# A change to a kernel

A Trainium2 kernel in Tile. Each change is traced through the code before it is run; then its result is given, and at the end why.

## The inputs

From the reference program:

~~~python
D_MODEL = 1024
BATCH = 1
SEQ = 256
DEPTH = 2
GRID_W = 64
CTX_LEN = 256
RWKV_HEADS = 8
RWKV_HEAD_DIM = 64
RWKV_WIDTH = RWKV_HEADS * RWKV_HEAD_DIM
DECAY_LORA = 64
AAA_LORA = 64
GN_EPS = 64e-5
NA_HEADS = 8
NA_HEAD_DIM = 64
NA_WIDTH = NA_HEADS * NA_HEAD_DIM
NA_WIN_R = 8
NA_WIN_C = 16
DIFF_HEADS = 4
DIFF_QK_DIM = 64
DIFF_V_DIM = 2 * DIFF_QK_DIM
DIFF_WIDTH = DIFF_HEADS * DIFF_V_DIM
Q_BLOCK = 128
ROPE_THETA = 10000.0
SUBLN_EPS = 1e-5
N_BRANCH = 3
BRANCH_WIDTH = 512
RMS_EPS = 1e-6
NEG_INF = -1e30
RWKV_SHIFT_WIDTH = 3 * RWKV_WIDTH + 2 * DECAY_LORA + 2 * AAA_LORA
DIFF_QKV_WIDTH = 2 * (DIFF_HEADS * 2 * DIFF_QK_DIM) + DIFF_WIDTH
IN_SIZES = (RWKV_SHIFT_WIDTH, RWKV_WIDTH,
            3 * NA_WIDTH, NA_WIDTH,
            DIFF_QKV_WIDTH, DIFF_WIDTH,
            N_BRANCH * D_MODEL)
D_IN = sum(IN_SIZES)
kernel_name = "hybrid_rwkv7_natten_diffattn_parallel_block"
_drawn_inputs = setup_inputs
def setup_inputs(seed: int = 0) -> dict:
    key = jax.random.key(seed)
    ks = jax.random.split(key, 26)
    f32 = jnp.float32
    D, L = D_MODEL, DEPTH
    nrm = lambda k, shape, s: jax.random.normal(k, shape, f32) * s
    return {
        "x": nrm(ks[0], (BATCH, SEQ, D), 1.0),
        "c": nrm(ks[1], (BATCH, D), 1.0),
        "ctx": nrm(ks[2], (BATCH, CTX_LEN, D), 1.0),
        "c_ctx": nrm(ks[3], (D,), 1.0),
        "w_mod": nrm(ks[4], (L, D, 3 * D), 0.5 * D ** -0.5),
        "b_mod": nrm(ks[5], (L, 3 * D), 0.02),
        "g_pre": 1.0 + nrm(ks[6], (L, D), 0.05),
        "g_post": 1.0 + nrm(ks[7], (L, D), 0.05),
        "w_in": nrm(ks[8], (L, D, D_IN), D ** -0.5),
        "shift_mu": jax.random.uniform(ks[9], (L, 2, RWKV_SHIFT_WIDTH), f32, 0.0, 0.5),
        "k_k": 0.85 + nrm(ks[10], (L, RWKV_WIDTH), 0.05),
        "k_a": 1.0 + nrm(ks[11], (L, RWKV_WIDTH), 0.05),
        "r_k": nrm(ks[12], (L, RWKV_HEADS, RWKV_HEAD_DIM), 0.1),
        "w0": jax.random.uniform(ks[13], (L, 2, RWKV_WIDTH), f32, -6.0, -1.0),
        "w_up": nrm(ks[14], (L, 2, DECAY_LORA, RWKV_WIDTH), 0.1),
        "a0": nrm(ks[15], (L, 2, RWKV_WIDTH), 0.1),
        "a_up": nrm(ks[16], (L, 2, AAA_LORA, RWKV_WIDTH), 0.5 * AAA_LORA ** -0.5),
        "ln_x_g": 1.0 + nrm(ks[17], (L, RWKV_WIDTH), 0.05),
        "ln_x_b": nrm(ks[18], (L, RWKV_WIDTH), 0.02),
        "rpb": nrm(ks[19], (L, NA_HEADS, 2 * NA_WIN_R - 1, 2 * NA_WIN_C - 1), 0.1),
        "lam_q": nrm(ks[20], (L, 2, DIFF_QK_DIM), 0.1),
        "lam_k": nrm(ks[21], (L, 2, DIFF_QK_DIM), 0.1),
        "diff_subln": 1.0 + nrm(ks[22], (L, DIFF_V_DIM), 0.05),
        "w_branch": nrm(ks[23], (L, N_BRANCH, BRANCH_WIDTH, D), BRANCH_WIDTH ** -0.5),
        "w_out": nrm(ks[24], (L, D, D), D ** -0.5),
    }
def setup_inputs(seed=0):
    import zlib
    import numpy as np
    out = dict(_drawn_inputs(seed))
    spreads = {}
    factors = {'g_post': 2.711,
     'a0': 4.408,
     'ln_x_g': 3.565,
     'ln_x_b': 8.0,
     'rpb': 41.576,
     'lam_k': 4.978,
     'diff_subln': 5.38}
    for name, (base, spread) in spreads.items():
        noise = np.random.default_rng([zlib.crc32(name.encode()), seed]).standard_normal(out[name].shape)
        drawn = base * np.exp(spread * noise) if base else spread * noise
        out[name] = __import__('jax').numpy.asarray(drawn.astype(out[name].dtype))
    for name, factor in factors.items():
        out[name] = (out[name] * factor).astype(out[name].dtype)
    return out
~~~

## The kernel

This version passes the check below. Parts that the changes do not touch are left out, as marked.

~~~python
import math
from contextlib import ExitStack
import numpy as np
import concourse.bass as bass
import concourse.tile as tile
from concourse import mybir
from concourse._compat import with_exitstack
F32 = mybir.dt.float32
F32R = mybir.dt.float32r
I32 = mybir.dt.int32
AF = mybir.ActivationFunctionType
ALU = mybir.AluOpType
AX = mybir.AxisListType
PSUM = bass.MemoryType.PSUM
DRAM = bass.MemoryType.DRAM
L = 2
NX = 256
T = 512
GN_EPS = 64e-5
SUBLN_EPS = 1e-5
RMS_EPS = 1e-6
NEG = -1e30
DECAY = math.exp(-0.5)
PCOL = {}
# ... lines 25 to 29 left out
NPC = _n
CCOL = {}
# ... lines 32 to 36 left out
NCC = _n
def _constants():
    p = np.arange(128)
    c = np.zeros((128, NCC), np.float32)
    def put(name, a):
        c[:, CCOL[name][0]:CCOL[name][1]] = a
# ... lines 43 to 49 left out
    tok = np.arange(NX)
    inv = np.float32(10000.0) ** (-np.arange(0, 32, 2, dtype=np.float32) / np.float32(32))
    ar = (tok // 64).astype(np.float32)[:, None] * inv
    ac = (tok % 64).astype(np.float32)[:, None] * inv
    ang = np.concatenate([ar, ar, ac, ac], -1).T
    rot = np.zeros((128, 128), np.float32)
# ... lines 56 to 62 left out
    cs = np.concatenate([np.tile(np.cos(ang), (2, 1)), np.tile(np.sin(ang), (2, 1))], 1)
    return c, cs
def _layout(x, c, ctx, c_ctx, w_mod, b_mod, g_pre, g_post, w_in, shift_mu, k_k, k_a, r_k,
            w0, w_up, a0, a_up, ln_x_g, ln_x_b, rpb, lam_q, lam_k, diff_subln, w_branch, w_out):
    A = np.asarray
    out = {}
    out["xt"] = np.concatenate([A(x)[0], A(ctx)[0]], 0)
    out["cv"] = np.stack([A(c)[0], A(c_ctx)], -1).reshape(8, 128, 2).transpose(1, 0, 2)
    def chunks(w, kc, nc_):
        l, r, cc = w.shape
        return w.reshape(l, r // (128 * kc), kc, 128, cc // nc_, nc_).transpose(0, 4, 1, 3, 2, 5)
# ... lines 74 to 76 left out
    out["wg"] = wm[:, :, :, 2].reshape(L, 8, 128, 2, 2, 256).transpose(0, 1, 3, 2, 4, 5)
    out["wi"] = chunks(A(w_in), 2, 256)
    wb = A(w_branch).reshape(L, 3, 2, 2, 128, 4, 256).transpose(0, 1, 5, 2, 4, 3, 6)
    out["wb"] = wb
    out["wo"] = chunks(A(w_out), 2, 256)
    def col(a):
        a = A(a).reshape(L, -1)
        return a.reshape(L, -1, 128).transpose(0, 2, 1)
# ... lines 85 to 90 left out
    b2 = np.broadcast_to(b2, (L, 2, 2, 32, 4, 128)).reshape(L, 128, 512)
    wide = lambda a: np.broadcast_to(a.reshape(L, 4, 1, 256), (L, 4, 32, 256)).reshape(L, 128, 256)
    out["rows"] = np.concatenate([b2, wide(bm[:, 2]), wide(A(g_post))], 2)
    out["lam"] = np.broadcast_to(
        np.concatenate([A(lam_q).reshape(L, 1, 128), A(lam_k).reshape(L, 1, 128)], 2), (L, 128, 256))
    twice = lambda w: np.concatenate([A(w).reshape(L, 2, 64, 2, 256).transpose(0, 3, 2, 1, 4)] * 2, 2)
    out["wup"], out["aup"] = twice(w_up), twice(a_up)
    ci = np.arange(64)
    cs = np.clip(ci - 8, 0, 48)
    ok = (ci[None] >= cs[:, None]) & (ci[None] < cs[:, None] + 16)
    ri = np.arange(4)
    dr = ri[None] - ri[:, None] + 7
    dc = np.clip(ci[None] - ci[:, None], -15, 15) + 15
    g = A(rpb)[:, :, dr[:, None, :, None], dc[None, :, None, :]]
    g = np.where(ok[None, None, None, :, None, :], g, np.float32(NEG))
    out["nb"] = g.reshape(L, 4, 2, 2, 128, 256).transpose(0, 3, 1, 4, 2, 5)
    out["cst"], out["cos"] = _constants()
    return {k: np.ascontiguousarray(v, dtype=np.float32) for k, v in out.items()}
NSLOT = 52
class K:
    def __init__(self, tc, io, out):
        self.tc, self.nc, self.io, self.out = tc, tc.nc, io, out
        self.n = 0
        self.have = {}
        self.in_order = False
        self.yl = [dict(inv=(59.8, 32.75), qq=(6, 9.66), step=(6, 6), na=(2.5, 1.19), diff=(0.8, 2.9),
                        A=(0, 0), B=(0, 4), G=(0, 0), C=(5.6, 7.2)),
                   dict(inv=(25.5, 54), qq=(6, 6.9), step=(6, 6), na=(0, 2.3), diff=(4.72, 8.12),
                        A=(0, 0), B=(0, 0), G=(0, 0), C=(8, 8))]
    def count(self):
        self.n += 1
        return self.n
    def slot(self, shape=(128, 512), dt=F32):
        self.n += 1
        return self.slab.tile(list(shape), dt, tag="k", name=f"k{self.n}")
    def small(self, w, dt=F32):
        self.n += 1
        return self.smp.tile([128, w], dt, tag=f"s{w}", bufs={1: 16, 8: 8}.get(w, 5), name=f"s{self.n}")
    def ps(self, tag, shape=(128, 512)):
        self.n += 1
        return self.psp.tile(list(shape), F32, tag=tag, bufs=self.psb.get(tag, 2), name=f"{tag}{self.n}")
    def act(self, out, in_, func=AF.Copy, **kw):
        return self.nc.scalar.activation(out=out, in_=in_, func=func, **kw)
    def dma(self, eng, out, in_):
        return eng.dma_start(out=out, in_=in_)
    def mset(self, eng, ap, v):
        return eng.memset(ap, v)
    def rcp(self, out, in_):
        return self.nc.vector.reciprocal(out=out, in_=in_)
    def cp(self, out, in_):
        return self.nc.vector.tensor_copy(out, in_)
    def red(self, out, in_, op, **kw):
        return self.nc.vector.tensor_reduce(out=out, in_=in_, axis=AX.X, op=op, **kw)
    def vtr(self, out, in_):
        return self.nc.vector.transpose(out=out, in_=in_)
    def tt(self, out, a, b, op, eng=None):
        return (eng or self.nc.vector).tensor_tensor(out=out, in0=a, in1=b, op=op)
    def ts(self, out, a, s1, s2=None, op0=ALU.mult, op1=None, eng=None):
        kw = dict(op1=op1) if op1 is not None else {}
        return (eng or self.nc.vector).tensor_scalar(out=out, in0=a, scalar1=s1, scalar2=s2, op0=op0, **kw)
    def stt(self, out, a, s, b, op0, op1):
        return self.nc.vector.scalar_tensor_tensor(out=out, in0=a, scalar=s, in1=b, op0=op0, op1=op1)
    def mm(self, out, lhsT, rhs, start=True, stop=True):
        return self.nc.tensor.matmul(out, lhsT=lhsT, rhs=rhs, start=start, stop=stop)
    def tr(self, out, in_):
        k = in_.shape[0]
        return self.nc.tensor.transpose(out, in_, self.ident[0:k, 0:k])
    def rsqrt(self, v, n, scale, eps, op=ALU.add, rows=128):
        a, b, y, t = (self.small(n) for _ in range(4))
        self.ts(a, v, scale, eps, ALU.mult, op)
        self.ts(y.bitcast(I32), a.bitcast(I32), -0.5, float(0x5F3759DF), ALU.mult, ALU.add)
        self.ts(b, a, -0.5 * 0.375 ** 3)
        self.tt(t, y, y, ALU.mult)
        self.tt(t, t, a, ALU.mult)
        self.stt(t, t, -10.0 / 3.0, t, ALU.add, ALU.mult)
        self.stt(y, t, 5.0, y, ALU.add, ALU.mult)
        self.tt(t, y, y, ALU.mult)
        self.tt(t, t, b, ALU.mult)
        self.stt(y, t, 1.5 * 0.375, y, ALU.add, ALU.mult)
        return y
    def chunk(self, ap, slab=False):
        self.n += 1
        w = self.slot() if slab else self.wr.tile([128, 512], F32, tag="wr", name=f"wr{self.n}")
        ins = self.dma(self.nc.sync, w, ap.rearrange("p a b -> p (a b)"))
        if self.in_order:
            self.tc.keep_in_program_order(ins)
        return w
    def split(self, ap):
        w = self.chunk(ap)
        h = self.wh.tile([128, 512], F32R, tag="wh", name=f"wh{self.n}")
        lo = self.wl.tile([128, 512], F32R, tag="wl", name=f"wl{self.n}")
        self.act(h, w)
        self.tt(lo, w, h.bitcast(F32), ALU.subtract)
        return (h.rearrange("p (a b) -> p a b", a=2), lo.rearrange("p (a b) -> p a b", a=2))
    def split_act(self, src, dhi, dlo, scale=None):
        if scale is None:
            self.act(dhi, src)
            self.tt(dlo, src, dhi.bitcast(F32), ALU.subtract)
        else:
            self.act(dhi, src, scale=scale)
            self.stt(dlo, src, scale, dhi.bitcast(F32), ALU.mult, ALU.subtract)
    def mm3(self, out, lh, rh, start, stop):
        self.mm(out, lh[0], rh[0], start, False)
        self.mm(out, lh[0], rh[1], False, False)
        self.mm(out, lh[1], rh[0], False, stop)
    def z_part(self, w, kh, p, j, c0, n):
        for k in range(2):
            kk = 2 * kh + k
            self.mm3(p[j], [a[:, k, 128 * j:128 * j + 128] for a in w],
                     [h[kk][:, c0:c0 + n] for h in self.h], kk == 0, kk == 7)
    def skewed(self, l, c, part, us):
        w = []
        for kh in range(4):
            w.append(self.split(self.io["wi"][l, c, kh]))
            part(w[kh], kh, 0)
            if kh:
                part(w[kh - 1], kh - 1, 1)
            if kh < 3:
                yield us
        part(w[3], 3, 1)
    def z_pair(self, l, c, c0, n):
        p = [self.ps("z", (128, n)) for _ in range(2)]
        yield from self.skewed(l, c, lambda w, kh, j: self.z_part(w, kh, p, j, c0, n), n * 0.0051)
        return p
    def z_tok(self, l, c, dst, off):
        p = [self.ps("z", (128, 2, 256)) for _ in range(2)]
        def part(w, kh, j):
            for t in range(2):
                for k in range(2):
                    kk = 2 * kh + k
                    c0 = 256 * j + 128 * t
                    self.mm3(p[j][:, t, :], [h[kk][:, c0:c0 + 128] for h in self.h],
                             [a[:, k, :] for a in w], kk == 0 and t == 0, kk == 7 and t == 1)
        yield from self.skewed(l, c, part, 2.6)
        for t in range(2):
            o = self.gs.tile([128, 2, 256], F32, tag="gs", name=f"gs{self.count()}_{t}")
            self.act(o, p[t])
            self.dma(self.nc.sync, dst[:, 2 * t:2 * t + 2, off:off + 256], o)
        yield 2.6
    def z_feat(self, l, c, n, dst, scale=1.0):
        p = yield from self.z_pair(l, c, 0, n)
        ts, store = self.stages(n)
        for j in range(2):
            self.act(ts[j], p[j], scale=scale)
        store(dst[:, :, :n])
        yield n * 0.0102
    def params(self, l):
        pc = self.par.tile([128, NPC], F32, tag="pc", bufs=2, name=f"pc{l}")
        self.dma(self.nc.gpsimd, pc, self.io["pc"][l])
        P = {k: pc[:, a:b] for k, (a, b) in PCOL.items()}
        P["dv"] = self.par.tile([128, 64], F32, tag="dv", bufs=2, name=f"dv{l}")
        return P
    def derived(self, l, P):
        d = P["dv"]
        late = self.tc.keep_in_program_order
        P["mu1"] = d[:, 0:14]
        late(self.tt(P["mu1"], P["mup"], P["mun"], ALU.add))
        late(self.ts(P["mu1"], P["mu1"], -1.0, 1.0, ALU.mult, ALU.add))
        P["kkh"] = d[:, 14:18]
        late(self.ts(P["kkh"], P["kk"], 0.5))
        P["ka2"] = d[:, 18:22]
        late(self.ts(P["ka2"], P["ka"], 0.5))
        P["ka1"] = d[:, 22:26]
        late(self.ts(P["ka1"], P["ka"], -0.5, 1.0, ALU.mult, ALU.add))
        P["a0h"] = d[:, 26:34]
        late(self.ts(P["a0h"], P["a0"], 0.5))
        P["w0h"] = d[:, 39:47]
        late(self.ts(P["w0h"], P["w0"], 0.5))
        li = 0.8 - 0.6 * math.exp(-0.3 * l)
        P["sub"] = d[:, 34:35]
        late(self.ts(P["sub"], P["subln"], 1.0 - li))
        lam = self.stage(256)
        self.dma(self.nc.gpsimd, lam, self.io["lam"][l])
        pr = lam[:, 0:128].rearrange("p (a b) -> p a b", a=2)
        late(self.tt(pr, pr, lam[:, 128:256].rearrange("p (a b) -> p a b", a=2), ALU.mult))
        e = d[:, 36:38]
        late(self.red(e, pr, ALU.add))
        self.act(e, e, AF.Exp)
        P["nlam"] = d[:, 38:39]
        late(self.tt(P["nlam"], d[:, 37:38], d[:, 36:37], ALU.subtract))
        late(self.ts(P["nlam"], P["nlam"], -li, None, ALU.add))
    def cvec(self):
        c = self.const.tile([128, 8, 2], F32, tag="cv", name="cv")
        th = self.const.tile([128, 8, 2], F32, tag="cvt", name="cvt")
        self.cs = self.const.tile([128, 8, 16, 2], F32, tag="cs", name="cs")
        self.dma(self.nc.sync, c, self.io["cv"])
        self.act(th, c, AF.Tanh, scale=0.5)
        self.stt(th, th, 1.0, c, ALU.add, ALU.mult)
        self.ts(self.cs, th.rearrange("p k (o s) -> p k o s", o=1).to_broadcast([128, 8, 16, 2]), 0.5)
    def mod_load(self, l, ws, n):
        for i in range(len(ws), min(n, 32)):
            ws.append(self.chunk(self.io["wm"][l, i // 8, i % 8], True))
    def mod_rows(self, l, P, ws):
        rows = self.slot()
        self.dma(self.nc.gpsimd, rows, self.io["rows"][l, :, 0:512])
        mp = self.ps("y", (128, 4, 128))
        A = self.par.tile([128, 2, 4, 2], F32, tag="mA", bufs=2, name=f"mA{l}")
        B = self.par.tile([128, 2, 4, 2], F32, tag="mB", bufs=2, name=f"mB{l}")
        gp = P["gpre"].rearrange("p (g q) -> p g q", q=2)
        P["A"], P["B"] = A.rearrange("p s g q -> p s (g q)"), B.rearrange("p s g q -> p s (g q)")
        for g in range(4):
            for k in range(8):
                for i in range(4):
                    ins = self.mm(mp[32 * i:32 * i + 32, g, :], self.cs[:, k].rearrange("p a b -> p (a b)"),
                                  ws[8 * g + k][:, 128 * i:128 * i + 128], k == 0, k == 7)
                    if l and g == k == i == 0:
                        self.tc.keep_in_program_order(ins)
                yield 0.3
            row = rows[:, 128 * g:128 * g + 128]
            self.tt(row, mp[:, g], row, ALU.add)
            tq = self.ps("z", (128, 2, 2, 32))
            self.tr(tq.rearrange("p a b c -> p (a b c)"), row)
            for s in range(2):
                self.stt(A[:, s, g], tq[:, 1, :, s], 1.0, gp[:, g], ALU.add, ALU.mult)
                self.act(B[:, s, g], tq[:, 0, :, s])
            self.have["mod", l, g] = True
            yield 0
    def mod_gate(self, l, P):
        mp = self.ps("y", (128, 256))
        for k in range(8):
            ws = [self.chunk(self.io["wg"][l, k, i]) for i in range(2)]
            for g in range(4):
                self.mm(mp[32 * g:32 * g + 32, :], self.cs[:, k].rearrange("p a b -> p (a b)"),
                        ws[g // 2][:, 256 * (g % 2):256 * (g % 2) + 256], k == 0, k == 7)
            yield 0.5
        row = self.stage(512)
        self.dma(self.nc.gpsimd, row, self.io["rows"][l, :, 512:1024])
        gt = self.par.tile([128, 256], F32, tag="gt", bufs=2, name=f"gt{l}")
        self.tt(gt, mp, row[:, 0:256], ALU.add)
        self.tt(gt, gt, row[:, 256:512], ALU.mult)
        for s in range(2):
            self.dma(self.nc.sync, self.td[l][:, s, :], gt[s:128:32, :])
    def gate_rows(self, l, s):
        G = [self.slot((128, 2, 256)) for _ in range(2)]
        for half in range(2):
            self.dma(self.nc.gpsimd, G[half],
                     self.td[l][2 * half:2 * half + 2, s, :].partition_broadcast(128))
        return [g.rearrange("p a b -> p (a b)") for g in G]
    def norm_rows(self, xs, inplace=False):
        ss = self.small(4)
        for t in range(2):
            for j in range(2):
                junk = self.stage(512)
                self.act(junk, xs[t][j], AF.Square, accum_out=ss[:, 2 * t + j:2 * t + j + 1])
        s2 = self.small(2)
        self.red(s2, ss.rearrange("p (t j) -> p t j", j=2), ALU.add)
        rs = self.rsqrt(s2, 2, 1.0 / 1024, RMS_EPS)
        hn = []
        for t in range(2):
            r = []
            for j in range(2):
                o = xs[t][j] if inplace else self.slot()
                if j == 0:
                    self.act(o, xs[t][j], AF.Copy, scale=rs[:, t:t + 1])
                else:
                    self.ts(o, xs[t][j], rs[:, t:t + 1])
                r.append(o)
            hn.append(r)
        return hn
    def turn_rows(self, hn, k, p):
        for t, h in enumerate(hn):
            ins = self.tr(p[:, 128 * t:128 * t + 128], h[k // 4][:, 128 * (k % 4):128 * (k % 4) + 128])
            if self.in_order and t == k == 0:
                self.tc.keep_in_program_order(ins)
    def h_new(self):
        self.h = ([self.slot(dt=F32R) for _ in range(8)], [self.slot(dt=F32R) for _ in range(8)])
    def start(self, l, P, xs, mod, ws, nr=T):
        self.in_order = l == 0
        self.mod_load(l, ws, 16)
        hn = self.norm_rows(xs[0:2], True) + self.norm_rows(xs[2:4], True)
        ht = []
        for _ in range(8 if l == 0 else 0):
            next(mod)
        for k in range(8):
            p = self.ps("b")
            self.turn_rows(hn, k, p)
            ht.append(self.slot())
            self.act(ht[k], p)
        self.h_new()
        chunks = (6, 2, 4)
        p = {}
        for g in range(5):
            while g < 4 and ("mod", l, g) not in self.have:
                next(mod, None)
            for i, c in enumerate(chunks if g else ()):
                if g == 1:
                    p[c] = [self.ps("zab"[i]) for _ in range(2)]
                w = self.split(self.io["wi"][l, c, g - 1])
                for j in range(2):
                    self.z_part(w, g - 1, p[c], j, 0, T)
            if g:
                self.mod_load(l, ws, 8 * g + 16)
            for k in (2 * g, 2 * g + 1) if g < 4 else ():
                for s in range(2):
                    c = slice(256 * s, 256 * s + 256)
                    self.ts(ht[k][:, c], ht[k][:, c], P["A"][:, s, k:k + 1], P["B"][:, s, k:k + 1], ALU.mult, ALU.add)
                self.split_act(ht[k], self.h[0][k], self.h[1][k])
        self.in_order = False
        self.now(mod)
        self.derived(l, P)
        self.rwkv_wa(l, P, p[6], 0, T)
        row = [self.rwkv_rows(l, P, 0, w, p[c], 0, T, True) for w, c in ((0, 2), (2, 4))]
        r = self.now(self.z_pair(l, 0, 0, nr))
        self.have["rx", l, 0] = True
        self.have["rz", l, 0] = row[0], self.rwkv_rows(l, P, 0, 1, r, 0, nr, nr == T) or [None, None], row[1]
    def stage(self, n):
        return self.gs.tile([128, n], F32, tag="gs", name=f"gs{self.count()}")
    def stages(self, n):
        if n <= 256:
            t = self.gs.tile([128, 2, n], F32, tag="gs", name=f"gs{self.count()}")
            return [t[:, 0, :], t[:, 1, :]], lambda dst: self.dma(self.nc.sync, dst, t)
        ts = [self.stage(n), self.stage(n)]
        def store(dst):
            for j in range(2):
                self.dma(self.nc.sync, dst[:, j, :], ts[j])
        return ts, store
    def pair_load(self, src, n, q=None):
        if n <= 256:
            t = self.slot((128, 2, n))
            self.dma(q or self.nc.gpsimd, t, src)
            return [t[:, 0, :], t[:, 1, :]]
        ts = [self.slot((128, n)) for _ in range(2)]
        for j in range(2):
            self.dma(q or self.nc.gpsimd, ts[j], src[:, j, :])
        return ts
    def shift(self, P, ps, j, n, o=None):
        if o is None:
            o = self.slot((128, n))
        self.act(o, ps, AF.Copy, scale=P["mu1"][:, j:j + 1])
        o3, p3 = (a.rearrange("p (s t) -> p s t", t=256) for a in (o, ps))
        self.stt(o3[:, :, 1:], p3[:, :, :-1], P["mup"][:, j:j + 1], o3[:, :, 1:], ALU.mult, ALU.add)
        self.stt(o3[:, :, :-1], p3[:, :, 1:], P["mun"][:, j:j + 1], o3[:, :, :-1], ALU.mult, ALU.add)
        return o
    def rwkv_wa(self, l, P, p, c0, n):
        wl, la = self.shift(P, p[0], 12, n), self.shift(P, p[1], 13, n)
        for s in range(c0 // 256, (c0 + n) // 256):
            c = slice(256 * s - c0, 256 * s - c0 + 256)
            t = self.slot((128, 256))
            self.act(t, wl[:, c], AF.Tanh)
            self.have["wa", l, s] = self.stacked(t), self.stacked(la[:, c])
    def stacked(self, x):
        o = self.slot((128, 2, 256), F32R)
        for d in range(2):
            h, w = slice(64 * d, 64 * d + 64), slice(64 - 64 * d, 128 - 64 * d)
            self.act(o[h, d], x[h])
            self.tt(o[w, d], x[h], o[h, d].bitcast(F32), ALU.subtract)
        return o
    def twin(self, ap):
        h, lo = self.slot((128, 2, 256), F32R), self.slot((128, 2, 256), F32R)
        w = self.wr.tile([128, 2, 256], F32, tag="wr", name=f"wr{self.count()}")
        self.dma(self.nc.gpsimd, w, ap)
        self.act(h, w)
        self.tt(lo, w, h.bitcast(F32), ALU.subtract, self.nc.gpsimd)
        return h, lo
    def lora(self, p, w, x, d, j):
        c = slice(128 * j, 128 * j + 128)
        self.mm(p, w[0][:, d, c], x[:, d], True, False)
        self.mm(p, w[1][:, d, c], x[:, d], False, True)
    def rwkv_rows(self, l, P, g, w, p, c0, n, keep=False):
        tile_ = lambda j: 2 * (2, 0, 4)[w] + 2 * g + j
        dst = self.rd[l][g][:, :, w, :]
        if not keep:
            ts, store = self.stages(n)
            for j in range(2):
                self.shift(P, p[j], tile_(j), n, ts[j])
            store(dst[:, :, c0:c0 + n])
            return None
        row = []
        for j in range(2):
            o = self.shift(P, p[j], tile_(j), n)
            if n > 256:
                self.dma(self.nc.gpsimd, dst[:, j, c0:c0 + n - 256], o[:, 0:n - 256])
            row.append(o[:, n - 256:n])
        return row
    def rwkv_z(self, l, P, g, c0, n, nr, keep=False):
        r = []
        for w, (c, m) in enumerate(((2 + g, n), (g, nr), (4 + g, n))):
            if m == 0:
                r.append([None, None])
                continue
            p = yield from self.z_pair(l, c, c0, m)
# ... lines 472 to 477 left out
    def rwkv(self, l, P, last):
        nq = NX if last else T
        H = None
        for sg in range(2):
            H = yield from self.rwkv_seg(l, P, sg, sg == 1 or not last, H)
    def rwkv_seg(self, l, P, sg, wy, H):
# ... lines 484 to 487 left out
        e["PC"] = self.par.tile([128, 4, 8], F32, tag="PC", bufs=2, name=f"PC{self.n}")
        e["UV"] = [self.k4.tile([128, 2, 8, 64], F32, tag="k4", name=f"UV{self.n}_{n}") for n in range(4)]
        e["Lab"] = self.inv.tile([128, 32, 64], F32, tag="Lab", name=f"Lab{self.n}")
# ... lines 491 to 497 left out
        H, Y = yield from self.rwkv_steps(e, H)
# ... lines 499 to 504 left out
        nc, l, P, sg = self.nc, e["l"], e["P"], e["sg"]
        rows = self.need("rx" if sg else "rz", l, g)
# ... lines 507 to 544 left out
        nc, P, j, G = self.nc, e["P"], i % 2, e["G"][i // 2]
# ... lines 546 to 560 left out
        self.act(kd, th, AF.Identity, scale=P["ka2"][:, i:i + 1], bias=P["ka1"][:, i:i + 1])
# ... lines 562 to 565 left out
    def pair_scaled(self, e, i):
        nc, P, wy, j, G, p = self.nc, e["P"], e["wy"], i % 2, e["G"][i // 2], e["pair"][i]
        La, th, kd, kkh, rS = p["La"], p["b"], p["k"], G["kkh"][:, j, :], G["r"][j]
        self.n += 1
        Pi = self.pi.tile([128, 2, 4, 65], F32, tag="pi", name=f"pi{self.n}")
# ... lines 571 to 575 left out
        self.act(Pv, La, AF.Exp, scale=0.5 * DECAY)
# ... lines 577 to 582 left out
        AR = self.k4.tile([128, 2, 4, 128], F32, tag="k4", name=f"ar{self.n}")
        BK = self.k4.tile([128, 2, 4, 128], F32, tag="k4", name=f"bk{self.n}")
# ... lines 585 to 594 left out
    def pair_scores(self, e, i):
        P, wy, W, j, G = e["P"], e["wy"], e["W"], i % 2, e["G"][i // 2]
# ... lines 597 to 622 left out
        if wy:
            RS = self.slot((128, 2, 4, 64))
# ... lines 625 to 637 left out
    def rwkv_inv(self, e):
        nc, Lab = self.nc, e["Lab"]
        rows = lambda d, q: slice(64 * d + 32 * q, 64 * d + 32 * q + 32)
        self.n += 1
        inv = lambda: self.inv.tile([128, 32, 32], F32, tag="X", bufs=3, name=f"X{self.count()}")
        X = inv()
# ... lines 644 to 653 left out
        for s in range(1, 31):
            m = 31 - s
            tmp = self.inv.tile([128, m, s], F32, tag="tmp", bufs=2, name=f"tmp{self.n}_{s}")
# ... lines 657 to 660 left out
        RA, RB = inv(), inv()
# ... lines 662 to 666 left out
        for hf in range(2):
            QQ = self.ps("a", (128, 16, 32))
            for k in range(16):
                for d in range(2):
                    rs, ra, cs = off(d)
                    N = RB if d == 0 else RA
# ... lines 673 to 677 left out
        for d in range(2):
            R = RA if d == 0 else RB
# ... lines 680 to 683 left out
        for hf in range(2):
            EE = self.ps("a", (128, 16, 32))
            for k in range(16):
                for d in range(2):
                    rs, ra, cs = off(d)
                    R = RA if d == 0 else RB
# ... lines 690 to 694 left out
    def rwkv_steps(self, e, H):
        wy, sg, Lab, UV, PC, S = e["wy"], e["sg"], e["Lab"], e["UV"], e["PC"], e["S"]
        half = lambda d: slice(64 * d, 64 * d + 64)
        Y = [self.slot((128, 8, 64)) for _ in range(2)] if wy else None
# ... lines 699 to 701 left out
        for n in range(4):
# ... lines 703 to 716 left out
            zs = self.k4.tile([128, 8, 64], F32, tag="k4", name=f"zs{self.n}_{n}")
# ... lines 718 to 725 left out
            if not (sg == 1 and n == 3):
# ... lines 727 to 730 left out
                Hn = self.st.tile([128, 8, 64], F32, tag="H", bufs=2, name=f"H{self.n}_{n}")
                pcb = PC[:, n].rearrange("p (h o) -> p h o", o=1).to_broadcast([128, 8, 64])
                src = hps
                if not first:
                    src = self.k4.tile([128, 8, 64], F32, tag="k4", name=f"ht{self.n}_{n}")
# ... lines 736 to 752 left out
            H = Hn
# ... lines 754 to 786 left out
    def rwkv_out(self, l, nq):
        return [o for g in range(2) for o in self.pair_load(self.od[l][g][:, :, :nq], nq)]
    def gate_load(self, l, b, g, c0, n, j=None):
        self.need("gate", l, 2 * b + g)
        shape = [128, 2, n] if j is None else [128, n]
        t = self.gl.tile(shape, F32, tag="gl", name=f"gl{self.count()}")
        src = self.gd[l][2 * b + g][:, :, c0:c0 + n]
        self.dma(self.nc.gpsimd, t, src if j is None else src[:, j, :])
        return t
    def gates(self, l, n, b):
        for g in range(2):
            p = yield from self.z_pair(l, (7, 15, 23)[b] + g, 0, n)
            ts, store = self.stages(n)
            for j in range(2):
                self.act(ts[j], p[j], AF.Tanh, scale=0.5)
                self.stt(ts[j], ts[j], 1.0, p[j], ALU.add, ALU.mult)
            store(self.gd[l][2 * b + g][:, :, :n])
            self.have["gate", l, 2 * b + g] = True
            yield n * 0.0102
    def mgates(self, l, n, b):
        for g in range(4):
            p = yield from self.z_pair(l, 25 + 4 * b + g, 0, n)
            ts, store = self.stages(n)
            for j in range(2):
                self.act(ts[j], p[j], AF.Tanh, scale=0.5)
            store(self.md[l][4 * b + g][:, :, :n])
            self.have["mgate", l, 4 * b + g] = True
            yield n * 0.0102
    def softmax(self, s, nk):
        m = self.small(1)
        self.red(m, s, ALU.max, negate=True)
        p, den = self.slot((128, nk)), self.small(1)
        self.act(p, s, AF.Exp, bias=m, accum_out=den)
        rd = self.small(1)
        self.rcp(rd, den)
        return p, rd, den
    def attn_z(self, l, w, nq):
        c = (9, 17)[w]
        for jj in range(2):
            yield from self.z_feat(l, c + jj, nq, self.qd[l][w][jj], 0.125)
            yield from self.z_feat(l, c + 2 + jj, T, self.kd[l][w][jj])
        for jj in range(2):
            yield from self.z_tok(l, c + 4 + jj, self.vd[l][w], 256 * jj)
        self.have["attn", l, w] = True
    def twice(self, src, n):
        t = self.k4.tile([128, 2, n], F32, tag="k4", name=f"tw{self.count()}")
        src = src.rearrange("(h p) t -> p h t", h=2)
        for m in range(2):
            self.dma(self.nc.sync, t[64 * m:64 * m + 64], src)
        return [t[:, 0, :], t[:, 1, :]]
    def qk_stack(self, i, q, k, nq, doubled):
# ... lines 838 to 856 left out
        def scores(out, c, k0):
            self.mm(out, a[:, c], b[:, k0:], True, False)
            self.mm(out, lo[:, c], b[:, k0:], False, True)
        return scores
    def pipe(self, units):
        n = max(len(u[0]) for u in units)
        for i in range(len(units) + n - 1):
            for s in range(n):
                if 0 <= i - s < len(units) and s < len(units[i - s][0]):
                    units[i - s][0][s]()
            yield units[min(i, len(units) - 1)][1]
    def attn(self, l, P, last):
        a = self.na(l, last)
        first, b = self.diff(l, P, last)
        n = len(a)
        for i, u in enumerate(first):
            f = a[n // 2 + 4 * i][0][0]
            a[n // 2 + 4 * i][0][0] = lambda f=f, u=u: (f(), u())
        yield from self.pipe(a + b)
    def na(self, l, last):
# ... lines 877 to 880 left out
        def pair(i):
            src = lambda d: d[l][0][i // 2][:, i % 2, :]
            q, k = self.twice(src(self.qd)[:, :nq], nq), self.twice(src(self.kd), T)
            s2.append([self.qk_stack(h, q[h], k[h], nq, True) for h in range(2)])
        pair(0)
        for g in range(2):
            t = self.k4.tile([128, 2, T], F32, tag="k4", name=f"at{self.count()}")
# ... lines 888 to 907 left out
        def turn(i, hp, qt):
            p = pr.pop((i, hp, qt))
            nt = 4 if qt < 2 else 2
            pt = self.ps("b", (128, nt, 128))
            for t in range(nt):
                self.tr(pt[:, t], p[:, 128 * t:128 * t + 128])
            for hf in range(nt // 2):
                key = i, hp, hf if qt < 2 else 2
                if qt % 2 == 0:
                    PT[key] = self.slot((128, 2, 256))
                self.act(PT[key][:, :, 128 * (qt % 2):128 * (qt % 2) + 128], pt[:, 2 * hf:2 * hf + 2])
# ... lines 919 to 937 left out
        units = [(i, hp, qt) for i in range(4) for qs in ((0, 1), (2, 3))[:1 if last else 2]
                 for hp in range(2) for qt in qs]
        return [([lambda f=f, u=u: f(*u) for f in (scores, turn, values)], self.yl[l]["na"][u[2] // 2])
                for u in units]
    def rope(self, x, cs):
        x = x[:, 0:256]
        rp = self.ps("b", (128, 256))
        self.mm(rp, self.rot, x)
        t = self.slot((128, 256))
        self.tt(t, rp, cs[:, 1, :], ALU.mult)
        self.tt(x, x, cs[:, 0, :], ALU.mult)
        self.tt(x, x, t, ALU.add)
    def diff(self, l, P, last):
# ... lines 951 to 953 left out
        raw, sc, v, cos = {}, {}, [], []
        O, op, pm, wt = {}, {}, {}, {}
        og, gts = [None] * 4, {}
        def load(g):
            self.need("attn", l, 1)
            if g == 0:
                cs = self.slot((128, 2, 256))
                self.dma(nc.gpsimd, cs, self.io["cos"].rearrange("p (a b) -> p a b", a=2))
                cos.append(cs)
            q = self.pair_load(self.qd[l][1][g][:, :, :nq], nq, nc.sync)
            k = self.pair_load(self.kd[l][1][g], T, nc.sync)
            for j in range(2):
                raw[2 * g + j] = q[j], k[j]
            if g == 0:
                for t in range(2):
                    v.extend(self.pair_load(self.vd[l][1][:, 2 * t:2 * t + 2, :], T, nc.sync))
        def turned(h):
            q, k = raw.pop(h)
            self.rope(q, cos[0])
            self.rope(k, cos[0])
            sc[h] = [self.qk_stack(m, q, k, nq, False) for m in range(2)]
        keys = lambda qt: (4, 0) if qt < 2 else (2, 256)
        def scores(qt, h, m):
            nk, k0 = keys(qt)
            s = self.ps("a", (128, 128 * nk))
            sc[h][m](s, slice(128 * qt, 128 * qt + 128), k0)
            pm[qt, h, m] = self.softmax(s, 128 * nk)
        def combine(qt, h):
            (p0, _, d0), (p1, r1, _) = pm[qt, h, 0], pm[qt, h, 1]
            c = self.small(1)
            self.stt(c, r1, P["nlam"], d0, ALU.mult, ALU.mult)
            self.stt(p0, p1, c, p0, ALU.mult, ALU.add)
        def first(qt, h):
            scores(qt, h, 0)
            scores(qt, h, 1)
            combine(qt, h)
            if qt == 0 and h == 0:
                load(1)
            if qt == 1 and h < 3:
                turned(h + 1)
        def turn(qt, h):
            nk, k0 = keys(qt)
            p0 = pm[qt, h, 0][0]
            pt = self.ps("b", (128, nk, 128))
            for t in range(nk):
                self.tr(pt[:, t], p0[:, 128 * t:128 * t + 128])
            wt[qt, h] = self.slot((128, nk, 128))
            self.act(wt[qt, h], pt)
        def values(qt, h):
            nk, k0 = keys(qt)
            if qt == 0:
                op[h] = self.ps("y", (128, nqt, 128))
                O[h] = self.slot((128, nqt, 128))
            for t in range(nk):
                self.mm(op[h][:, qt, :], wt[qt, h][:, t], v[t + k0 // 128][:, 128 * h:128 * h + 128],
                        t == 0, t == nk - 1)
            self.act(O[h][:, qt], op[h][:, qt], scale=pm[qt, h, 0][1])
        def norm(g):
            ss = self.small(2 * nqt)
            for j in range(2):
                sq = self.slot((128, nqt, 128))
                self.act(sq, O[2 * g + j], AF.Square)
                self.red(ss[:, nqt * j:nqt * j + nqt], sq, ALU.add)
            gts[g] = [self.gate_load(l, 2, g, 256 * s, 256) for s in range(nqt // 2)]
            rs = self.rsqrt(ss, 2 * nqt, 1.0 / 128, SUBLN_EPS).rearrange("p (a b o) -> p a b o", a=2, o=1)
            for j in range(2):
                self.tt(O[2 * g + j], O[2 * g + j], rs[:, j].to_broadcast([128, nqt, 128]), ALU.mult)
        def close(g):
            for h in (2 * g, 2 * g + 1):
                og[h] = self.slot((128, nq))
                for s in range(nqt // 2):
                    p = self.ps("b", (128, 256))
                    for t in range(2):
                        self.tr(p[:, 128 * t:128 * t + 128], O[h][:, 2 * s + t])
                    self.stt(og[h][:, 256 * s:256 * s + 256], p, P["sub"], gts[g][s][:, h % 2], ALU.mult, ALU.mult)
            if g:
                self.have["og", l, 2] = og
        nop = lambda: None
        units = []
        for h in range(4):
            for qt in range(nqt):
                units.append(([lambda f=f, u=(qt, h): f(*u) for f in (first, turn, values)],
                              self.yl[l]["diff"][qt // 2]))
            if h % 2:
                units.append(([nop, nop, nop, lambda g=h // 2: norm(g), lambda g=h // 2: close(g)], 0))
        return (lambda: load(0), lambda: turned(0)), units
    def merge(self, l, b, acc, nq):
        while ("og", l, b) not in self.have:
            yield None
        og = []
        for o in self.have["og", l, b] if b else self.rwkv_out(l, nq):
            og.append((self.slot((128, nq), F32R), self.slot((128, nq), F32R)))
            self.split_act(o, *og[-1])
        ths = []
        for c in range(4):
            w = [self.split(self.io["wb"][l, b, c, kh]) for kh in range(2)]
            for a in range(len(ths), min(c + 2, 4)):
                self.need("mgate", l, 4 * b + a)
                ths.append(self.pair_load(self.md[l][4 * b + a][:, :, :nq], nq))
            for j in range(2):
                dt = 2 * c + j
                th = ths[c][j]
                p = self.ps("zab"[dt % 3] if b == 2 else "z", (128, nq))
                for k in range(4):
                    self.mm3(p, [a[:, k % 2, 128 * j:128 * j + 128] for a in w[k // 2]], og[k], k == 0, k == 3)
                if acc[dt] is None:
                    acc[dt] = self.slot((128, nq))
                    self.stt(acc[dt], th, 1.0, p, ALU.add, ALU.mult)
                else:
                    self.stt(th, th, 1.0, p, ALU.add, ALU.mult)
                    self.tt(acc[dt], acc[dt], th, ALU.add, self.nc.gpsimd)
            yield nq * 0.0102
    def merged(self, acc, nq):
        s = []
        for k in range(8):
            hl = (self.slot((128, nq), F32R), self.slot((128, nq), F32R))
            self.split_act(acc[k], *hl, scale=0.25)
            s.append(hl)
        return s
    def outproj(self, l, s, ns, ss, ahead):
        G = [self.gate_rows(l, st) for st in range(ns)]
        y = []
        for t in range(2 * ns):
            yt = self.k4.tile([128, 2, 512], F32, tag="k4", name=f"y{self.count()}")
            y.append([yt[:, 0, :], yt[:, 1, :]])
        for c in range(4):
            p = [self.ps("za"[c % 2], (128, 2, 256)) for _ in range(ns)]
            for kh in range(4):
                w = self.split(self.io["wo"][l, c, kh])
                ahead(4 * c + kh)
                for t in range(2 * ns):
                    for k in range(2):
                        kk = 2 * kh + k
                        self.mm3(p[t // 2][:, t % 2, :], [a[:, 128 * t:128 * t + 128] for a in s[kk]],
                                 [a[:, k, :] for a in w], kk == 0 and t % 2 == 0, kk == 7 and t % 2 == 1)
            cs = slice(256 * (c % 2), 256 * (c % 2) + 256)
            for t in range(2 * ns):
                pt = p[t // 2][:, t % 2, :]
                self.act(self.stage(256), pt, AF.Square, accum_out=ss[:, 4 * t + c:4 * t + c + 1])
                self.tt(y[t][c // 2][:, cs], pt, G[t // 2][c // 2][:, cs], ALU.mult)
        return y
    def rows_load(self, src, t, xs):
        xs.append([self.slot(), self.slot()])
        for j in range(2):
            self.dma(self.nc.sync, xs[t][j], src[128 * t:128 * t + 128, 512 * j:512 * j + 512])
    def residual(self, y, ss, xs, last):
        n = len(y)
        s2 = self.small(n)
        self.red(s2, ss.rearrange("p (t j) -> p t j", j=4), ALU.add)
        rs = self.rsqrt(s2, n, 1.0 / 1024, RMS_EPS)
        for t in range(n):
            for j in range(2):
                rows = slice(128 * t, 128 * t + 128)
                xo = xs[t][j]
                self.stt(xo, y[t][j], rs[:, t:t + 1], xo, ALU.mult, ALU.add)
                if last:
                    self.dma(self.nc.sync, self.out[rows, 512 * j:512 * j + 512], xo)
                elif t < 2:
                    self.dma(self.nc.gpsimd, self.xd[rows, 512 * j:512 * j + 512], xo)
    def run(self):
        tc, nc, io = self.tc, self.nc, self.io
        with ExitStack() as es:
            pool = lambda name, bufs, **kw: es.enter_context(tc.tile_pool(name=name, bufs=bufs, **kw))
# ... lines 1117 to 1122 left out
            self.pi = pool("pi", 1)
            self.inv = pool("inv", 1)
            self.st = pool("st", 1)
            self.gs, self.gl = pool("gs", 2), pool("gl", 2)
# ... lines 1127 to 1129 left out
            dt_ = lambda n, shape: dr.tile(list(shape), F32, tag=n, name=n)
            pairs = lambda n, l, m: [dt_(f"{n}{l}_{i}", (128, 2, T)) for i in range(m)]
            self.gd = [pairs("gd", l, 6) for l in range(L)]
            self.md = [pairs("md", l, 12) for l in range(L)]
# ... lines 1134 to 1139 left out
            self.xd = dr.tile([NX, 1024], F32, tag="xd", name="xd")
            self.cvec()
            xs = []
            for t in range(4):
                o = self.k4.tile([128, 2, 512], F32, tag="k4", name=f"x{t}")
                self.dma(self.nc.sync, o, io["xt"][128 * t:128 * t + 128].rearrange("p (a b) -> p a b", a=2))
                xs.append([o[:, 0, :], o[:, 1, :]])
            cst = self.const.tile([128, NCC], F32, tag="cst", name="cst")
            self.dma(nc.gpsimd, cst, io["cst"])
            for k, (a, b) in CCOL.items():
                setattr(self, k, cst[:, a:b])
            P = self.params(0)
            ws = []
            self.start(0, P, xs, self.mod_rows(0, P, ws), ws)
            for l in range(L):
                last = l == L - 1
                nq = NX if last else T
                acc = [None] * 8
                PN = None if last else self.params(l + 1)
                def mods():
                    if l == 0:
                        yield from self.mod_gate(l, P)
                    if not last:
                        yield from self.mod_gate(l + 1, PN)
                def zs():
# ... lines 1165 to 1177 left out
                fill = self.chain(self.both(mods(), zs()), self.merge(l, 0, acc, nq), self.merge(l, 1, acc, nq))
                self.weave(self.rwkv(l, P, last), fill, False)
                self.weave(self.attn(l, P, last), fill)
                self.now(self.merge(l, 2, acc, nq))
                s = self.merged(acc, nq)
                xsrc = io["xt"] if l == 0 else self.xd
                ws, xs = [], []
                if not last:
                    mod = self.mod_rows(l + 1, PN, ws)
                def ahead(i):
                    if i % 4 == 3 and i // 4 < (2 if last else 4):
                        self.rows_load(xsrc, i // 4, xs)
                    if not last and i >= 4:
                        self.mod_load(l + 1, ws, i)
                ss = self.small(8 if last else 16)
                y = self.outproj(l, s, 1 if last else 2, ss, ahead)
                if not last:
                    next(mod)
                self.residual(y, ss, xs, last)
                if not last:
                    self.start(l + 1, PN, xs, mod, ws, NX)
                P = PN
    def chain(self, *gens):
        for g in gens:
            yield from g
    def both(self, *gens):
        gens = list(gens)
        while gens:
            for g in list(gens):
                try:
                    yield next(g)
                except StopIteration:
                    gens.remove(g)
    def now(self, gen):
        try:
            while True:
                next(gen)
        except StopIteration as e:
            return e.value
    def need(self, *key):
        while key not in self.have:
            if next(self.fill) is None:
                raise RuntimeError(f"nothing provides {key}")
        return self.have[key]
    def weave(self, main, fill, drain=True):
        self.fill = fill
        debt = 0.0
        while True:
            try:
                w = next(main)
            except StopIteration:
                break
            debt += w
            while debt > 0:
                f = next(fill, None)
                if f is None:
                    break
                debt -= f
# ... lines 1236 to 1238 left out
def kernel(**inputs):
    import concourse.bacc as _bacc
    from concourse.bass_utils import run_bass_kernel_spmd as _run
    arrays = _layout(**inputs)
    nc = _bacc.Bacc("TRN2", target_bir_lowering=False, num_devices=1)
    io = {k: nc.dram_tensor(f"in_{k}", v.shape, F32, kind="ExternalInput").ap() for k, v in arrays.items()}
    out = nc.dram_tensor("out_x", (NX, 1024), F32, kind="ExternalOutput").ap()
    with tile.TileContext(nc) as tc:
        K(tc, io, out).run()
    r = _run(nc, [{f"in_{k}": v for k, v in arrays.items()}], core_ids=[0])
    return r.results[0]["out_x"].reshape(1, NX, 1024)
~~~

## The check

Each version is built for the chip and then run in the instruction-level simulator with its race detector on. The run must end, and the outputs must be finite and agree with the reference within bounds. A version can fail by a data race, a semaphore race, a deadlock, NaN or inf, wrong values, a read of memory that it has not written, or a refusal by the build. The simulator fills memory that was never written with NaN and refuses most reads of bytes that still belong to an earlier tile. Tile gives a tile its slot at its first write; tiles of one tag take their slots in the order in which the code first writes them, while other ready work may be reordered; a deadlock over slots is found when the kernel is built.

## Change 1, to the kernel above

~~~diff
--- before.py
+++ after.py
@@ -113,9 +113,9 @@
         self.n = 0
         self.have = {}
         self.in_order = False
-        self.yl = [dict(inv=(59.8, 32.75), qq=(6, 9.66), step=(6, 6), na=(2.5, 1.19), diff=(0.8, 2.9),
+        self.yl = [dict(inv=(59.8, 32.75), qq=(6, 9.66), step=(6, 6), na=(2.5, 1.19), diff=(0.8, 2.9), nd=(2, 5),
                         A=(0, 0), B=(0, 4), G=(0, 0), C=(5.6, 7.2)),
-                   dict(inv=(25.5, 54), qq=(6, 6.9), step=(6, 6), na=(0, 2.3), diff=(4.72, 8.12),
+                   dict(inv=(25.5, 54), qq=(6, 6.9), step=(6, 6), na=(1.0, 2.3), diff=(3, 8.12), nd=(0, 2),
                         A=(0, 0), B=(0, 0), G=(0, 0), C=(8, 8))]
     def count(self):
         self.n += 1
@@ -175,8 +175,8 @@
         if self.in_order:
             self.tc.keep_in_program_order(ins)
         return w
-    def split(self, ap):
-        w = self.chunk(ap)
+    def split(self, ap, w=None):
+        w = self.chunk(ap) if w is None else w
         h = self.wh.tile([128, 512], F32R, tag="wh", name=f"wh{self.n}")
         lo = self.wl.tile([128, 512], F32R, tag="wl", name=f"wl{self.n}")
         self.act(h, w)
@@ -282,7 +282,10 @@
             ws.append(self.chunk(self.io["wm"][l, i // 8, i % 8], True))
     def mod_rows(self, l, P, ws):
         rows = self.slot()
-        self.dma(self.nc.gpsimd, rows, self.io["rows"][l, :, 0:512])
+        ins = self.dma(self.nc.sync, rows, self.io["rows"][l, :, 0:512])
+        if self.in_order:
+            self.tc.keep_in_program_order(ins)
+        yield 0
         mp = self.ps("y", (128, 4, 128))
         A = self.par.tile([128, 2, 4, 2], F32, tag="mA", bufs=2, name=f"mA{l}")
         B = self.par.tile([128, 2, 4, 2], F32, tag="mB", bufs=2, name=f"mB{l}")
@@ -352,44 +355,53 @@
             ins = self.tr(p[:, 128 * t:128 * t + 128], h[k // 4][:, 128 * (k % 4):128 * (k % 4) + 128])
             if self.in_order and t == k == 0:
                 self.tc.keep_in_program_order(ins)
+    def h_feat(self, P, hn, k):
+        p = self.ps("b")
+        self.turn_rows(hn, k, p)
+        t = self.slot()
+        for s in range(2):
+            c = slice(256 * s, 256 * s + 256)
+            A, B = P["A"][:, s, k:k + 1], P["B"][:, s, k:k + 1]
+            self.ts(t[:, c], p[:, c], A, B, ALU.mult, ALU.add)
+            self.act(self.h[0][k][:, c], p[:, c], AF.Identity, scale=A, bias=B)
+        self.tt(self.h[1][k], t, self.h[0][k].bitcast(F32), ALU.subtract)
     def h_new(self):
         self.h = ([self.slot(dt=F32R) for _ in range(8)], [self.slot(dt=F32R) for _ in range(8)])
     def start(self, l, P, xs, mod, ws, nr=T):
         self.in_order = l == 0
-        self.mod_load(l, ws, 16)
+        chunks = (6, 2)
+        raw = {}
+        def load(g):
+            self.mod_load(l, ws, 8 * g + 8)
+            for c in chunks if l == 0 and g < 4 else ():
+                raw[c, g] = self.chunk(self.io["wi"][l, c, g])
+        if l == 0:
+            next(mod)
+        load(0)
+        load(1)
         hn = self.norm_rows(xs[0:2], True) + self.norm_rows(xs[2:4], True)
-        ht = []
-        for _ in range(8 if l == 0 else 0):
-            next(mod)
-        for k in range(8):
-            p = self.ps("b")
-            self.turn_rows(hn, k, p)
-            ht.append(self.slot())
-            self.act(ht[k], p)
         self.h_new()
-        chunks = (6, 2, 4)
         p = {}
         for g in range(5):
-            while g < 4 and ("mod", l, g) not in self.have:
-                next(mod, None)
+            if g < 4:
+                while ("mod", l, g) not in self.have:
+                    next(mod, None)
+                for k in (2 * g, 2 * g + 1):
+                    self.h_feat(P, hn, k)
             for i, c in enumerate(chunks if g else ()):
                 if g == 1:
                     p[c] = [self.ps("zab"[i]) for _ in range(2)]
-                w = self.split(self.io["wi"][l, c, g - 1])
+                w = self.split(self.io["wi"][l, c, g - 1], raw.get((c, g - 1)))
                 for j in range(2):
                     self.z_part(w, g - 1, p[c], j, 0, T)
             if g:
-                self.mod_load(l, ws, 8 * g + 16)
-            for k in (2 * g, 2 * g + 1) if g < 4 else ():
-                for s in range(2):
-                    c = slice(256 * s, 256 * s + 256)
-                    self.ts(ht[k][:, c], ht[k][:, c], P["A"][:, s, k:k + 1], P["B"][:, s, k:k + 1], ALU.mult, ALU.add)
-                self.split_act(ht[k], self.h[0][k], self.h[1][k])
+                load(g + 1)
         self.in_order = False
         self.now(mod)
         self.derived(l, P)
         self.rwkv_wa(l, P, p[6], 0, T)
-        row = [self.rwkv_rows(l, P, 0, w, p[c], 0, T, True) for w, c in ((0, 2), (2, 4))]
+        row = [self.rwkv_rows(l, P, 0, w, p[c], 0, T, True) for w, c in ((0, 2),)]
+        row.append(self.rwkv_rows(l, P, 0, 2, self.now(self.z_pair(l, 4, 0, T)), 0, T, True))
         r = self.now(self.z_pair(l, 0, 0, nr))
         self.have["rx", l, 0] = True
         self.have["rz", l, 0] = row[0], self.rwkv_rows(l, P, 0, 1, r, 0, nr, nr == T) or [None, None], row[1]
@@ -1035,7 +1047,7 @@
                 units.append(([lambda f=f, u=(qt, h): f(*u) for f in (first, turn, values)],
                               self.yl[l]["diff"][qt // 2]))
             if h % 2:
-                units.append(([nop, nop, nop, lambda g=h // 2: norm(g), lambda g=h // 2: close(g)], 0))
+                units.append(([nop, nop, nop, lambda g=h // 2: norm(g), lambda g=h // 2: close(g)], self.yl[l]["nd"][h // 2]))
         return (lambda: load(0), lambda: turned(0)), units
     def merge(self, l, b, acc, nq):
         while ("og", l, b) not in self.have:
@@ -1193,6 +1205,7 @@
                 y = self.outproj(l, s, 1 if last else 2, ss, ahead)
                 if not last:
                     next(mod)
+                    next(mod)
                 self.residual(y, ss, xs, last)
                 if not last:
                     self.start(l + 1, PN, xs, mod, ws, NX)
~~~

### Trace

1. Hunks in order.
   - `yl`: new key `nd`; at l=1, `na[0]` goes 0 to 1.0 and `diff[0]` 4.72 to 3. These are weaving weights only.
   - `split(ap, w=None)`: accepts an already loaded `wr` tile.
   - `mod_rows`: the `rows` DMA moves from gpsimd to sync, is kept in order at l=0, and is followed by a new `yield 0`.
   - `h_feat` (new): PSUM tag `b`, one `k` slot `t`, and `h[0][k]`, `h[1][k]`.
   - `start`: `load`/`raw` prefetch; `ht` is gone; `chunks` is `(6, 2)`; chunk 4 goes through `z_pair`.
   - `diff`: norm units weigh `nd[h // 2]`.
   - `run`: a second `next(mod)`.

2. Generator position. At l=0 the one `next(mod)` stops at the new `yield 0`, after the `rows` DMA. At l=1, `run` calls `next(mod)` twice: the first stops there, the second runs g=0, k=0 and stops at `yield 0.3`, where the single call used to stop. That k=0 step reads `ws[0]`. `ahead` has called `mod_load(l + 1, ws, i)` up to i=15, so `ws` holds 15 chunks. The index exists.

3. Are the `ws` chunks present at each mod group?
   - Group g reads `ws[8g..8g+7]`.
   - `load(0)` and `load(1)` bring the list to 16, enough for g=0 and g=1.
   - After the z parts of trip g=1, `load(2)` gives 24, used by mod 2 on trip g=2. After g=2, `load(3)` gives 32, used on g=3.
   - `load(4)` and `load(5)` stop at `min(n, 32)`.
   - The old call after trip g was `8 * g + 16`, and `load(g + 1)` asks `8*(g+1)+8`, the same number.

   Prefetch depth for `wm` is unchanged.

4. Does `raw` hold the right weights? `raw[c, g]` is filled from `io["wi"][l, c, g]` for g<4 at l=0. Trip g reads `raw.get((c, g - 1))`: trip 1 takes (6,0) and (2,0), loaded by `load(0)`; trip 2 takes those of `load(1)`; trip 4 takes (6,3) and (2,3) from `load(3)` at the end of trip 2. At l=1 the dict is empty, `get` gives None, and `self.chunk(ap)` loads as before. Every key is present.

5. Can the `wr` ring block? First writes go (6,0), (2,0), (6,1), (2,1), then two more per trip. Consumption has the same order. At most four are unread in code order, since trip 1 reads two before `load(2)` adds two. The depth of `wr` is in omitted lines. With fewer than four slots, (2,1) would wait for the split of (6,0), which is `self.act(h, w)` and `self.tt(lo, w, ...)`. Those need that chunk plus first-use `wh`/`wl` slots, and neither instruction is itself marked `keep_in_program_order`. For its inputs the marked PE transpose needs only the normalised rows and the constant, and it is kept behind mod group 0, which reads no `wr` tile. No cycle shows in the printed lines.

6. Tile names: `split` with a given `w` does not advance `self.n`. On trips 2 to 4 at l=0 the splits for chunks 6 and 2 carry the same `wh{self.n}`. Is that a fault? The slots rotate by `tag="wh"`, and each call creates its own tile object, so contents do not alias through the name. Builder behaviour on equal names is not printed. Tag defaults come from a variable name and are reused in loops, so a shared label is ordinary there, though a small doubt remains.

7. PSUM.
   - On trip 1, `p[6]` takes two `z` tiles and `p[2]` two `a` tiles, both accumulating through trip 4. `mod_rows` opens `tq` on `z` on trips 2 and 3 while `p[6]` is live; the old loop had that same order of `z` tiles and the same lifetimes, so the `z` demand is identical.
   - Formerly `p[4]` held two `b` tiles throughout. `h_feat` now needs `b` inside the loop, and nothing else holds it since `chunks` lost 4. Each `p` there ends after two `ts` and two `act` reads.
   - The `z_pair(l, 4, 0, T)` call needs two `z` tiles after `rwkv_wa` has read `p[6]`. They are freed by then.
   - `y` holds only `mp`.

   No bank shortage arises.

8. `h_feat` operands and hazards.
   - ACT does `Identity` with `scale=A, bias=B`, both `[128,1]` SBUF operands of fp32. The Trainium skill's ScalarE page gives exactly `func(scale * in + bias)` with per-partition pointers.
   - DVE `ts` takes the PSUM tile as its only tensor input, which is legal.
   - DVE and ACT both read one bank of `p`. The PSUM page says even read against read of two engines collides, but both accesses are of one tile, where dependency tracking serialises a same-bank pair of two engines.
   - `tt` takes `t` and `h0` from SBUF on the same partitions.

9. Values. `t` holds `A*p + B` in fp32 and `h0` its reduced-precision form. `h1 = t - h0`, so `h0 + h1` restores `t`, and a last-bit difference between the ACT and DVE arithmetic is absorbed. `A[:, s, g]` is written by `stt` and `B[:, s, g]` by `act` inside mod group g. `P["A"][:, s, k:k+1]` with k in {2g, 2g+1} is column g, q, and the `while ("mod", l, g)` loop runs first. The rows of `hn` are normalised in place earlier, which matches the removed `ht` path.

10. Lifetimes and `k` slots (52). Rows stay alive until k=7 on trip 3.
   - At l=0 the rows sit in `k4`, and no new `k4` tile is made inside `start`.
   - At l=1 they occupy 8 slots where `ht` took 8. Peak in trip 0 code order: 8 rows, 1 `rows`, 16 `ws`, two `t`, four `h` tiles, about 31. By trip 3: 8 + 1 + 8 + 16 plus a `t`, about 34.

   The `h` tiles are first written gradually, in the order t, h0, h1, as coded. Space closes with room.

11. Chunk 4 later: `rwkv_rows(l, P, 0, 2, ...)` has the same arguments as before, `P["mu1"]` is set by the preceding `derived`, and `self.h` is complete. `row[1]` is still the w=2 entry, so the `rz` tuple keeps its order.

12. Weaving weights. `pipe` yields the last unit's weight for its four trailing trips too, so at l=0 `nd[1]=5` adds about 25 of debt, and merges run earlier against the diff tail. At l=1, sixteen na units add 16. Merge 0 or 1 stops with `yield None` when its `og` is missing, and `weave` breaks on that. Extra pulls only provide `need` keys or run merge steps sooner. Live merge slots are roughly acc 8, og 12, ths 4 to 6 at l=0. The diff tail holds v 4, O 2, og up to 4, and the stacks, among others. `qk_stack`, `scores` and the `zs` body are left out, so this peak cannot be formed exactly; the visible part stays below 52.

13. Weighing. The dataflow, indices, PSUM tags and operand legality all hold in the printed lines. Residual doubts are slot pressure from the reweighting and the repeated tile names, neither shown as a fault. The riskiest new access is the paired ACT and DVE read of `p` with `P["A"]`/`P["B"]`, closed by the `while ("mod", l, g) not in self.have` loop and tile dependency tracking. The forecast is a pass.

Verdict before the run: it passes the check (chance of passing: 80 in 100).

### Result

The version passed the check.

## Why change 1 passed

A near version deadlocked:

~~~text
DeadlockException: Deadlock detected!
Tile pi219_1195 (needed by I-1197, InstMemset from kernel.py::137) is waiting for a slot of tag 'pi' of pool 'pi' (bufs=1); all of that tag's slots are held by pi188_1041.
Tile b113_546 (needed by I-547, InstMatmult from kernel.py::157) is waiting for a slot of tag 'b' of pool 'psp' (bufs=2); all of that tag's slots are held by b91_467, b92_468.
If the tiles on a line above must be live at the same time, raise bufs= for their tag or give some of them another tag.
  line 1258, in kernel: with tile.TileContext(nc) as tc:
~~~

From that version to this one:

~~~diff
--- before.py
+++ after.py
@@ -370,5 +370,5 @@
     def start(self, l, P, xs, mod, ws, nr=T):
         self.in_order = l == 0
-        chunks = (6, 2, 4)
+        chunks = (6, 2)
         raw = {}
         def load(g):
@@ -401,5 +401,6 @@
         self.derived(l, P)
         self.rwkv_wa(l, P, p[6], 0, T)
-        row = [self.rwkv_rows(l, P, 0, w, p[c], 0, T, True) for w, c in ((0, 2), (2, 4))]
+        row = [self.rwkv_rows(l, P, 0, w, p[c], 0, T, True) for w, c in ((0, 2),)]
+        row.append(self.rwkv_rows(l, P, 0, 2, self.now(self.z_pair(l, 4, 0, T)), 0, T, True))
         r = self.now(self.z_pair(l, 0, 0, nr))
         self.have["rx", l, 0] = True
~~~

The easiest place to break was PSUM tag `b`, which the message shows with two slots. `h_feat` now opens `self.ps("b")` inside the group loop, once per k. In the near version `chunks = (6, 2, 4)` also made trip 1 run `p[c] = [self.ps("zab"[i]) for _ in range(2)]` with i = 2, so `p[4]` took both `b` slots.

`p[4]` accumulates until kk = 7 on trip 4 and is read only after the loop. On trip 2, `h_feat` for k = 4 asks for a `b` tile, yet `p[4]` cannot finish without h[4] to h[7], which those transposes feed. That is a cycle. The message agrees: `b113_546`, needed by an `InstMatmult`, waits while `b91_467` and `b92_468` hold the tag. They are `p[4]`: the names carry `self.n`, and counting it through the printed code gives 91 and 92 to its two `ps` calls and 113 to `h_feat` for k = 4. The `pi` line is likely later work stalled behind it.

`chunks = (6, 2)` keeps the long accumulators on `z` and `a`. Chunk 4 goes through `z_pair` after the loop, on `z`, once `rwkv_wa` has read `p[6]`.

The kernel before the change also put `p[4]` on `b`. It was protected because all eight `turn_rows` into `b`, with their copies to `ht`, came before `p` was opened. The rule is slot accounting, from the code and the message.

The trace in hindsight. The forecast was right. Step 7 decided it: "nothing else holds it since `chunks` lost 4", and the later chunk 4 `z` tiles come after `p[6]` is read. The near version confirms that reason, though step 13 ranked the paired ACT and DVE read of `p` as riskiest.



Steps 5 and 12 rested partly on left-out lines: the depth of `wr`, and the bodies of `qk_stack` and `scores`. The pass settles for this version that the `wr` prefetch, the reused `wh`/`wl` names and the reweighted slot pressure cause no build deadlock. It settles nothing about the chip.

To carry over. When a change moves short-lived PSUM tiles into a loop, check which accumulators stay open across that loop on the same tag, and whether they need the results of those short tiles to finish.
